# A change to a kernel

A Trainium2 kernel in raw Bass. Each change is traced through the code before it is run; then its result is given, and at the end why.

## The inputs

From the reference program:

~~~python
D_MODEL = 1024
BATCH = 1
SEQ = 256
DEPTH = 2
N_MEM = 256
D_FF = 2816
EPS = 1e-6
GLA_HEADS = 4
GLA_DK = D_MODEL // 2 // GLA_HEADS
GLA_DV = D_MODEL // GLA_HEADS
GLA_GATE_RANK = 16
GLA_GATE_TAU = 16.0
GLA_CHUNK = 64
MLA_HEADS = 8
MLA_Q_RANK = 384
MLA_KV_RANK = 256
MLA_NOPE = 128
MLA_ROPE = 64
MLA_DV = 128
ROPE_BASE = 10000.0
Q_BLOCK = 128
MEM_HEADS = 4
MEM_DH = 128
MEM_Q_WIDTH = MEM_HEADS * MEM_DH
MIX_WIDTH = D_MODEL + MEM_Q_WIDTH
GLA_WIDTHS = (GLA_HEADS * GLA_DK, GLA_HEADS * GLA_DK, GLA_HEADS * GLA_DV,
              GLA_GATE_RANK, GLA_HEADS * GLA_DV, MEM_Q_WIDTH)
GLA_IN = sum(GLA_WIDTHS)
GLA_SPLITS = tuple(int(c) for c in np.cumsum(GLA_WIDTHS)[:-1])
MLA_WIDTHS = (MLA_Q_RANK, MLA_KV_RANK, MLA_ROPE, MEM_Q_WIDTH)
MLA_IN = sum(MLA_WIDTHS)
MLA_SPLITS = tuple(int(c) for c in np.cumsum(MLA_WIDTHS)[:-1])
N_GLA = (DEPTH + 1) // 2
N_MLA = DEPTH // 2
DEPTH_2 = 1
D_MIX = D_MODEL
D_LRU = D_MIX // 2
LRU_HEADS = 8
CONV_WIDTH = 4
LRU_C = 8.0
def setup_inputs(seed=0):
    out = dict(first_inputs(seed))
    for name, value in second_inputs(seed + 1).items():
        if name != "x":
            out[name + "_2"] = value
    return out
def setup_inputs(seed=0):
    import zlib
    import numpy as np
    out = dict(_drawn_inputs(seed))
    spreads = {}
    factors = {'ffn1_norm': 3.083,
     'ffn2_norm': 3.936,
     'mem_norm': 7.709,
     'memq_norm': 8.0,
     'memk_norm': 8.0,
     'gla_out_norm': 4.093,
     'mla_q_norm': 8.0,
     'mla_kv_norm': 8.0,
     'mla_qn_norm': 8.0,
     'mla_qr_norm': 8.0,
     'mla_kn_norm': 8.0,
     'mla_kr_norm': 8.0,
     'norm1_g_2': 4.01,
     'conv_b_2': 3.542,
     'lru_ba_f_2': 29.041,
     'lru_bx_f_2': 27.014,
     'lru_ba_b_2': 33.028,
     'lru_bx_b_2': 21.443,
     'norm2_g_2': 4.974,
     'normf_g_2': 22.856}
    for name, (base, spread) in spreads.items():
        noise = np.random.default_rng([zlib.crc32(name.encode()), seed]).standard_normal(out[name].shape)
        drawn = base * np.exp(spread * noise) if base else spread * noise
        out[name] = __import__('jax').numpy.asarray(drawn.astype(out[name].dtype))
    for name, factor in factors.items():
        out[name] = (out[name] * factor).astype(out[name].dtype)
    return out
~~~

## The kernel

This version passes the check below. Parts that the changes do not touch are left out, as marked.

~~~python
from contextlib import ExitStack
import concourse.bass as bass
from concourse import mybir
import numpy as np
ALU = mybir.AluOpType
ACT = mybir.ActivationFunctionType
AX = mybir.AxisListType
F32 = mybir.dt.float32
F32R = mybir.dt.float32r
BF16 = mybir.dt.bfloat16
I32 = mybir.dt.int32
P = 128
D = 1024
KD = D // P
T = 256
TT = T // P
FF = 2816
EPS = 1e-6
# ... lines 19 to 23 left out
GH, GDK, GDV, GRANK, GC = 4, 128, 256, 16, 64
TAU = 16.0
MH, NOPE, ROPE, MDV = 8, 128, 64, 128
QR, KVR = 384, 256
EH, EDH = 4, 128
MEMW = EH * EDH
CAT = (D + MEMW) // P
DL = 512
CT = DL // P
CONV = 4
LRU_C = 8.0
# ... lines 35 to 41 stand in the diff
MIX_SLOTS = 4
NEG = -1.0e30
VROW = {}
def _pack(names):
    at = 0
    for name, n in names:
        VROW[name] = at
        at += n
    return at
NVA = _pack([("ffn1", 16), ("ffn2", 16), ("mix", 16), ("mem", 16), ("norm1", 8), ("norm2", 8), ("gla_b", 4),
# ... lines 52 to 59 stand in the diff
    i = np.arange(P)
    c[:, C_ID:C_ID + P] = np.eye(P)
    c[:, C_ONES:C_ONES + P] = 1.0
    c[:, C_BLK:C_BLK + P] = (i[:, None] // ROPE) == (i[None, :] // ROPE)
    rot = np.zeros((P, P), np.float32)
    h = ROPE // 2
    for m in range(P):
        if m % ROPE < h:
            rot[m + h, m] = -1.0
        else:
            rot[m - h, m] = 1.0
    c[:, C_ROT:C_ROT + P] = rot
    c[:, C_CAUSAL:C_CAUSAL + P] = np.where(i[None, :] <= i[:, None], 0.0, NEG)
    c[:, C_GMASK:C_GMASK + P] = (i[:, None] // GC == i[None, :] // GC) & (i[:, None] <= i[None, :])
    c[:, C_IOTA:C_IOTA + CAP] = 1.0 + np.arange(CAP)
# ... lines 75 to 80 stand in the diff
    ang = np.arange(T, dtype=np.float32)[:, None] * inv[None, :].astype(np.float32)
    cos, sin = np.cos(ang).T, np.sin(ang).T
    return np.concatenate([np.tile(cos, (4, 1)), np.tile(sin, (4, 1))], axis=1).astype(np.float32)
def fourier_constants():
    n = np.arange(P)
    wd = 2 * np.pi * ((n[:, None] * n[None, :]) % P) / P
    s = np.arange(T)
    ws = 2 * np.pi * ((s[:, None] * s[None, :]) % T) / T
    scale = 1.0 / np.sqrt(T * P)
    cs = np.cos(ws).reshape(TT, P, T).transpose(1, 0, 2).reshape(P, TT * T)
    ss = -np.sin(ws).reshape(TT, P, T).transpose(1, 0, 2).reshape(P, TT * T)
    return np.concatenate([np.cos(wd) * scale, np.sin(wd) * scale, cs, ss], axis=1).astype(np.float32)
def program(nc, A, out):
    ctx = ExitStack()
    with ctx:
        def sem(name):
            return ctx.enter_context(nc.semaphore(name))
# ... lines 98 to 112 left out
        xT = words(KD * T).rearrange("p (k t) -> p k t", k=KD)
        xn = words(TT * D).rearrange("p (t d) -> p t d", t=TT)
# ... lines 115 to 120 left out
        cst = words(NCONST)
        ident, ones = cst[:, C_ID:C_ID + P], cst[:, C_ONES:C_ONES + P]
        blk, rotm = cst[:, C_BLK:C_BLK + P], cst[:, C_ROT:C_ROT + P]
        causal, gmask = cst[:, C_CAUSAL:C_CAUSAL + P], cst[:, C_GMASK:C_GMASK + P].bitcast(I32)
        mean = cst[:, C_MEAN:C_MEAN + P]
        iota, pidx, epsc = cst[:, C_IOTA:C_IOTA + CAP], cst[:, C_PIDX:C_PIDX + 1], cst[:, C_EPS:C_EPS + 1]
        vec = words(NVA + NVB)
        lam8 = words(8)
        small = words(256)
        rrow = words(T)
        x = xnT.rearrange("p k t -> p (k t)").rearrange("p (t d) -> p t d", t=TT)
        sq = xn.rearrange("p t d -> p (t d)")
        xs = sq.rearrange("p (k t) -> p k t", k=KD)
        up_sb = sq[:, 2 * T:4 * T].rearrange("p (j t) -> p j t", j=2)
        rcol = small[:, 28:30]
# ... lines 136 to 148 left out
        def vcol(name, i=0):
            base = VROW[name] + (NVA if name in ("ba_f", "bx_f", "lam_f", "ba_b", "bx_b", "lam_b") else 0)
            return vec[:, base + i:base + i + 1]
        ps = ctx.enter_context(nc.psum_tensor("ps", [P, 8, HALF], F32))
# ... lines 153 to 180 left out
        router_loaded = sem("router_loaded")
# ... lines 182 to 205 left out
        tile_done = sem("tile_done")
        act_out = sem("act_out")
        dve_out = sem("dve_out")
        act_chain = sem("act_chain")
        dve_chain = sem("dve_chain")
# ... lines 211 to 213 left out
        y_bank = sem("y_bank")
        nsq_done = sem("nsq_done")
        sum_done = sem("sum_done")
        rsum_done = sem("rsum_done")
        r_root = sem("r_root")
        r_done = sem("r_done")
# ... lines 220 to 225 stand in the diff
        memT_done = sem("memT_done")
        stored = sem("stored")
        vec_loaded = sem("vec_loaded")
        zero_ready = sem("zero_ready")
        mem_ssq = sem("mem_ssq")
        mem_n = sem("mem_n")
# ... lines 232 to 268 left out
        r_aff = sem("r_aff")
# ... lines 270 to 293 left out
        def plan(name, bnk, eng):
            count[eng] += 1
            where[name] = (len(order), bnk, eng, count[eng])
            order.append(name)
        def done(name):
            return where[name][0] + 1
        def out_of(name):
            _, _, eng, n = where[name]
            return (act_out if eng == "act" else dve_out), n
        def tbank(name):
            return bank(where[name][1])
# ... lines 305 to 364 left out
        for nms, eng in ([(f"qn{2 * pr}", f"qn{2 * pr + 1}", f"qr{pr}"), "both"] for pr in range(MH // 2)):
# ... lines 366 to 412 left out
        for i in range(1, CT):
            plan(f"fo{i}", g % 8, "dve")
            g += 1
        for i in range(CT):
            for t in range(TT):
                plan(f"fa{i}{t}", g % 8, "dve")
# ... lines 419 to 426 stand in the diff
        plan("xr2", 6, "act")
        plan("xr3", 7, "act")
        plan("slt", 2, "dve")
        plan("cum", 3, "dve")
        prev, seen = {}, {}
        for name in order:
            b = where[name][1]
            prev[name] = seen.get(b)
            seen[b] = name
# ... lines 436 to 451 left out
        def mix_slot_free(eng, n):
# ... lines 453 to 474 left out
            eng.wait_ge(tile_done, done(task))
# ... lines 476 to 513 left out
        def mix_hi_part(key):
            kind, i = hi_home[split_no[key]]
            return sq if kind == "squares" else slot(i) if kind == "ring" else view(i, SLOT)
        def view(off, n):
            assert off + n <= ARENA
            return arena[:, off:off + n]
        def flat(ap):
            return ap.rearrange("p a b -> p (a b)")
        def v3(off, a, b):
            return view(off, a * b).rearrange("p (a b) -> p a b", a=a)
        xT_lo = v3(6160, KD, T)
        hid_lo = view(8208, 4 * CW).rearrange("p (b j t) -> p b j t", b=2, j=2)
        PAR = (0, 0, 1, 1)
        def w_hi(f, b, i):
            return view((9232, 0)[1 - b if f == 3 else b] + i * SLOT, SLOT)
# ... lines 529 to 541 left out
        al_T = view(17408, T)
        alow_w = view(17664, KD * GRANK).rearrange("p (k c) -> p k c", k=KD)
        alow_hi = view(18048, KD * GRANK).rearrange("p (k c) -> p k c", k=KD)
        alpha_w = view(8208, GH * GDK)
# ... lines 546 to 551 left out
        gout = view(17792, GDV)
        resetm = memT.rearrange("p k t -> p (k t)")[:, 0:GH * T]
        cq, ckv, krt = v3(9216, 3, T), v3(9984, 2, T), view(10496, T)
        qn_T, qr_T = v3(10752, MH, T), v3(12800, MH // 2, T)
        kn_T = v3(13824, MH, T)
        rope_t = view(17424, 2 * T)
# ... lines 558 to 561 left out
        ul = view(8208, CT * 260).rearrange("p (c t) -> p c t", c=CT)
# ... lines 563 to 565 left out
        fab = view(12320, 8 * T).rearrange("p (i t c) -> p i t c", i=CT, t=TT)
        fc = view(14368, NFOUR)
        lw = view(16252, 16 * P).rearrange("p (m c n) -> p m c n", m=4, c=CT)
        esilu, ehid, ehT = [flat(memhat)[:, i * HALF:(i + 1) * HALF] for i in range(3)]
        xe = flat(memhat)[:, 3 * HALF:3 * HALF + KD * CAP].rearrange("p (k s) -> p k s", k=KD)
        eout = flat(xT)[:, 0:2 * HALF].rearrange("p (h n) -> p h n", h=2)
        E0 = 8 * SLOT
        aff = v3(E0, TT, NE)
        slot_rows = v3(E0 + 32, TT, NE + 1)
        S1 = v3(E0 + 72, TT, CAP)
# ... lines 576 to 586 stand in the diff
            if isinstance(c, int) and c < 2 and f != 2:
                if f:
                    eng.wait_ge(used, NCH * f)
            else:
                eng.wait_ge(used, NCH * f + c - 1)
        def filled(f, c, b):
# ... lines 593 to 601 left out
        def _(sp):
            def w8(w, c0, n):
                return w.rearrange("(k p) n -> p k n", p=P)[:, :, c0:c0 + n]
            def gu_loads(f, c, b):
                L, second = f // 2, f % 2
                wg, wu = [A[f"ffn{second + 1}_w_{n}"][L] for n in ("gate", "up")]
# ... lines 608 to 614 left out
            def dn_load(f, c, b):
                wd = A[f"ffn{f % 2 + 1}_w_down"][f // 2]
# ... lines 617 to 624 left out
            def ffn_loads(f):
                p = PAR[f]
                if f == 0:
# ... lines 628 to 630 left out
                    sp.dma_start(mem_rows, A["mem"][0].rearrange("(t p) d -> p t d", p=P)).then_inc(mem_loaded, 16)
# ... lines 632 to 639 left out
            def mix_loads(n0, n1):
                for n in range(n0, n1):
# ... lines 642 to 648 left out
                    if what.startswith("memkv"):
                        dst, src = s.rearrange("p (k n) -> p k n", k=KD), w8(A["mem_w_kv"][int(what[-1])], i * CW, CW)
                    elif what == "gla":
                        dst, src = s.rearrange("p (k n) -> p k n", k=KD), w8(A["gla_w_in"][0], i, CW)
                    elif what == "mla":
                        dst, src = s.rearrange("p (k n) -> p k n", k=KD)[:, :, 0:i[1]], w8(A["mla_w_in"][0], i[0], i[1])
                        if i[1] < CW:
                            sp.dma_start(s.rearrange("p (k n) -> p k n", k=KD)[:, :, i[1]:CW],
                                         w8(A["mla_w_in"][0], i[0] + P, ROPE)).then_inc(mix_ready[n % MIX_SLOTS], 16)
                    elif what == "uq":
                        w = s[:, 0:3 * 384].rearrange("p (k n) -> p k n", k=3)
                        parts = [(w[:, :, h * NOPE:(h + 1) * NOPE], h * (NOPE + ROPE), NOPE) for h in range(2)]
                        parts += [(w[:, :, 2 * NOPE + h * ROPE:2 * NOPE + (h + 1) * ROPE], h * (NOPE + ROPE) + NOPE, ROPE)
                                  for h in range(2)]
                        for dst, c, width in parts[:-1]:
# ... lines 664 to 687 left out
            sp.dma_start(ident, A["const"][:, C_ID:C_ID + P]).then_inc(ident_loaded, 16)
            for t in range(TT):
                sp.dma_start(xn[:, t, :], A["x"][0][t * P:(t + 1) * P, :]).then_inc(x_loaded[t], 16)
# ... lines 691 to 694 left out
            sp.dma_start(rope_t, A["rope"]).then_inc(rope_loaded, 16)
# ... lines 696 to 699 left out
            for i, key in enumerate(LATE):
                sp.dma_start(mslot(key).rearrange("p (k n) -> p k n", k=KD), w8(A["w_in_2"], key[1] * CW, CW)).then_inc(late_loaded[i], 16)
            mix_loads(NMLA + 5, len(mix_slots))
            sp.wait_ge(dn_used, NFFN * NCH)
            for i in range(12):
                if i == 0:
                    sp.wait_ge(tile_done, done("fo3"))
                if i == 2:
                    sp.wait_ge(lru_in, 1)
                if i == 3:
                    sp.wait_ge(tile_done, done("fb3"))
# ... lines 711 to 795 left out
        def _(pe):
            def begin(name):
                if prev[name] is not None:
                    pe.wait_ge(*out_of(prev[name]))
            def end(ins):
                ins.then_inc(tile_done, 1)
            def fed(n, b):
                pe.wait_ge(xnT_dve, 4 * n + b + 1)
            def mean_square(n, to):
                pe.wait_ge(sum_done, n + 1)
                return pe.matmul(to[:, 0:T], mean, sq[:, 0:T], start=True, stop=True)
            def zero_y():
                for b in range(4, 8):
                    pe.matmul(bank(b), zero_bf[0:1, 0:P], zero_bf[0:1, :], start=True, stop=False,
                              skip_group_check=True)
            def ffn(f):
# ... lines 812 to 817 left out
                def gate_up_first(b):
                    if f:
                        pe.wait_ge(gu_split, NCH * f * 2 + 2)
                    for k in range(KD if f else 0):
                        if k % 2 == 0:
                            fed(n, k // 2)
                        for j in range(2):
                            for i in range(2):
                                y = ps[:, 2 * b + j, i * T:(i + 1) * T]
                                for m, (w_, x_) in enumerate(terms(b, i, j, k)):
                                    ins = pe.matmul(y, w_, x_, start=(k == i == m == 0), stop=(k == KD - 1 and m == 2),
                                                    skip_group_check=True)
# ... lines 830 to 885 left out
            def mem_turn():
                pe.wait_ge(r_done, 1)
# ... lines 888 to 936 left out
            def piece(name):
                _, sq, _, vals, m, _ = pieces[piece_no[name]]
# ... lines 939 to 959 left out
            def head_values(kind, values, h):
# ... lines 961 to 963 left out
                for mt in range(TT):
                    q0 = P if causal_ and mt else 0
                    ins = pe.matmul(tbank(f"{tag}.pv{h}")[:, q0:T], values[:, mt, h * P:(h + 1) * P],
                                    pT[:, h % 2, mt * T + q0:(mt + 1) * T], start=(mt == 0), stop=(mt == 1),
                                    skip_group_check=True)
# ... lines 969 to 1212 left out
            for k in range(KD):
                if k % 2 == 0:
                    fed(6, k // 2)
                for i in range(CT):
# ... lines 1217 to 1221 left out
                    if k == KD - 1:
                        end(ins)
            end(mean_square(6, tbank("R6")))
            def gate_or_four(w, i):
                wt = weights(("win2", (2 if w == "lg" else 4) + i // 2))
                begin(f"{w}{i}")
                end(turned_split(f"{w}{i}", wt, (i % 2) * P, XNT))
# ... lines 1229 to 1232 left out
            for dr in range(2):
                for j, w in enumerate("ri"):
                    for i in range(CT):
                        begin(f"l{w}{dr}{i}")
                        pe.wait_ge(conv_done, i + 1)
                        end(pe.matmul(tbank(f"l{w}{dr}{i}")[:, 0:T], lw[:, 2 * dr + j, i, :], conv[:, i, :],
# ... lines 1239 to 1242 left out
            for i in range(CT):
                pe.wait_ge(*out_of(f"fo{i}"))
                for t in range(TT):
                    begin(f"fa{i}{t}")
                    end(pe.matmul(tbank(f"fa{i}{t}")[:, 0:2 * P], four[:, i, t * P:(t + 1) * P], fc[:, 0:2 * P],
                                  start=True, stop=True))
            for i in range(CT):
                begin(f"fb{i}")
# ... lines 1251 to 1253 left out
                        at = 2 * P + (2 * cs + t) * T
                        ins = pe.matmul(tbank(f"fb{i}")[:, 0:T], fab[:, i, t, cs * P:(cs + 1) * P], fc[:, at:at + T],
                                        start=(cs == 0 and t == 0), stop=(cs == 1 and t == 1))
                end(ins)
            project_out()
            pe.wait_ge(rwg_done, 1)
# ... lines 1260 to 1268 stand in the diff
                for k in range(4):
                    ins = pe.matmul(tbank(f"xr{2 * t + h}")[:, k * P:(k + 1) * P], xT[:, 4 * h + k, t * P:(t + 1) * P],
                                    ident, start=(k == 0), stop=False, skip_group_check=True)
                end(ins)
            def keep_warm(n):
# ... lines 1274 to 1295 stand in the diff
            pe.wait_ge(r_work, 1)
            for t in range(TT):
                ins = pe.transpose(tbank("slt")[:, t * NE:(t + 1) * NE], work[0:NE, t * P:(t + 1) * P],
                                   ident[0:NE, 0:NE])
            end(ins)
            keep_warm(WARM[1])
            begin("cum")
            pe.wait_ge(tri_ready, 1)
            pe.wait_ge(*out_of("slt"))
            for i, (t, m, of) in enumerate(((0, tri, 0), (1, ones, 0), (1, tri, 1))):
                ins = pe.matmul(tbank("cum")[:, t * NE:(t + 1) * NE], m, mask[:, of, :], start=(i == 0), stop=(i != 1),
                                skip_group_check=True)
            end(ins)
            keep_warm(WARM[2])
            for i in range(4):
                pe.wait_ge(*out_of(f"xr{i}"))
            def gather(e, first=False):
                pe.wait_ge(onehot_ready, e + 1)
                for k in range(KD):
                    for t in range(TT):
                        b = bank(2) if first and k >= KD // 2 else bank(1)
                        ins = pe.matmul(b[:, T + k * CAP:T + (k + 1) * CAP], xn[:, t, k * P:(k + 1) * P], S1[:, t, :],
                                        start=(t == 0 and k in (0, KD // 2 if first else 0)), stop=(t == TT - 1),
                                        skip_group_check=True)
# ... lines 1320 to 1322 left out
            def combine(e, h, tiles=range(TT)):
                pe.wait_ge((eo_act, eo_dve)[h], e + 1)
                for t in tiles:
                    ins = pe.matmul(ybank[:, t, h, :], pe_T[:, t, :], eout[:, h, :], start=False, stop=False,
                                    skip_group_check=True)
                    ins.then_inc(y_done if h == 0 or t == 0 else cmb_done, 1)
            def expert(e, n0, q, first=False, third=False):
# ... lines 1330 to 1337 left out
                for i in range(8):
                    half = i // 4
# ... lines 1340 to 1348 left out
                    for kk in range(2):
                        k = 2 * (i % 4) + kk
                        for j in range(NJ):
                            ins = pe.matmul(ps[j * CAP:(j + 1) * CAP, half, :], xe[:, k, :],
# ... lines 1353 to 1400 left out
        def _(act):
            chain = [0]
            def link(ins):
                chain[0] += 1
                ins.then_inc(act_chain, 1)
                act.wait_ge(act_chain, chain[0])
# ... lines 1407 to 1415 left out
            def squares(b):
                act.activation(sq[:, b * 2 * T:(b + 1) * 2 * T], flat(xT[:, 2 * b:2 * b + 2, :]),
                               ACT.Square).then_inc(nsq_done, 1)
            def root(of):
                act.activation(rrow, of, ACT.Sqrt, bias=epsc).then_inc(r_root, 1)
# ... lines 1421 to 1452 left out
            def ffn(f):
# ... lines 1454 to 1457 left out
                if f == 0:
                    act.wait_ge(mem_loaded, 16)
                    for t in range(TT):
                        act.activation(memT[:, 4 * t:4 * t + 4, :], mem_rows[:, t, :], ACT.Square,
                                       accum_out=small[:, 18 + t:19 + t]).then_inc(mem_ssq, 1)
# ... lines 1463 to 1465 left out
                if f == 0:
                    act.wait_ge(mem_ssq, 2)
                    act.activation(small[:, 18:20], small[:, 18:20], ACT.Sqrt, bias=epsc, scale=1.0 / D).then_inc(mem_ssq, 1)
# ... lines 1469 to 1491 left out
            def evac(name, dst, src=None, func=ACT.Copy, **kw):
                if where[name][2] != "act":
                    return
                act.wait_ge(tile_done, done(name))
                src = tbank(name)[:, 0:T] if src is None else src
                act.activation(dst, src, func, **kw).then_inc(act_out, 1)
            def mem_kv(L, n):
                for h in range(EH):
# ... lines 1500 to 1502 left out
                    if h == 2:
                        act.wait_ge(tile_done, done(f"R{n}"))
# ... lines 1505 to 1510 left out
            def piece_squares(name):
                i = piece_no[name]
                _, sq, _, vals, _, _ = pieces[i]
                if i >= 2:
                    act.wait_ge(tile_done, done(pieces[i - 2][0]))
# ... lines 1516 to 1526 left out
            def piece_root(name):
# ... lines 1528 to 1530 left out
                act.activation(rs[:, 0:n], rs[:, 0:n], ACT.Exp, scale=-0.5).then_inc(rs_done, 1)
# ... lines 1532 to 1541 left out
            def head_exp(kind, i):
                tag, n, causal_, _, at, before = kind
                act.wait_ge(mx_done, before + i + 1)
                for t in range(TT):
                    m = (t + 1) * P if causal_ else T
                    ins = act.activation(pp[:, i % 4, t, 0:m], tbank(f"{tag}.sc{i}")[:, t * T:t * T + m], ACT.Exp,
                                         bias=stat(at, i, 0)[:, t:t + 1], accum_out=stat(at, i, 4)[:, t:t + 1])
                ins.then_inc(act_out, 1)
            def head_copy(kind, h):
                tag, n, causal_, _, at, before = kind
                act.wait_ge(tile_done, done(f"{tag}.tr{h}"))
# ... lines 1553 to 1569 left out
            act.dma_start(vec, A["vecs"][:, 0:NVA + NVB]).then_inc(vec_loaded, 16)
# ... lines 1571 to 1581 left out
            act.dma_start(cst[:, P:NCONST], A["const"][:, P:NCONST]).then_inc(const_loaded, 16)
            act.dma_start(alow_w, A["vecs"][:, NVA + NVB:NVEC].rearrange("p (k c) -> p k c", k=KD)).then_inc(alow_loaded, 16)
# ... lines 1584 to 1589 left out
            act.dma_start(alpha_w[0:GRANK, :], A["gla_w_alpha"][0]).then_inc(alpha_loaded, 16)
            act.dma_start(gout, A["gla_out_norm"][0].partition_broadcast(P)).then_inc(gout_loaded, 16)
# ... lines 1592 to 1606 left out
            act.activation(small[:, 20:28], lam8, ACT.Exp, scale=-1.0).then_inc(lam_exp, 1)
            act.activation(bcum, bcum, ACT.Ln, bias=1.0).then_inc(g_ln, 1)
            split_ahead(("gla", 1024 + CW))
            act.wait_ge(g_diff, 2)
            act.activation(qi, bcum, ACT.Exp, scale=1.0 / TAU).then_inc(g_exp, 1)
            act.activation(qe, gt1, ACT.Exp, scale=1.0 / TAU).then_inc(g_exp, 1)
            act.activation(ke, gt1, ACT.Exp, scale=-1.0 / TAU).then_inc(g_exp, 1)
            act.wait_ge(g_diff, 3)
            act.activation(kdec, kdec, ACT.Exp, scale=1.0 / TAU).then_inc(g_exp, 1)
# ... lines 1616 to 1637 left out
            def gla_squares():
                for t in range(TT):
                    for h in range(GH):
# ... lines 1641 to 1643 left out
                        act.activation(gt1[:, h, :], o_rows[:, t, h * GDV:(h + 1) * GDV], ACT.Square,
                                       accum_out=small[:, 32 + 4 * t + h:33 + 4 * t + h]).then_inc(go_ssq, 1)
            def gla_root():
                act.wait_ge(go_ssq, TT * GH)
                act.activation(small[:, 32:40], small[:, 32:40], ACT.Sqrt, bias=epsc, scale=1.0 / GDV).then_inc(go_ssq, 1)
# ... lines 1649 to 1733 left out
            cat_part(1, 5, "m.pv7")
            for s in WOUT[1][:-2]:
                split_ahead(("wout1", s))
            act.wait_ge(wout_used, CAT // 2 + 1)
            split_gu(3, 0, 1)
            feed(5)
# ... lines 1740 to 1746 stand in the diff
                split_mix(("win2", i))
            act.activation(small[:, 46:47], epsc, ACT.Sqrt)
            evac("R6", rrow, func=ACT.Sqrt, bias=epsc)
            for s in WOUT2[:3]:
                split_mix(("wout2", s))
            for dr in range(2):
                r_, i_, a_, b_ = lru_bufs(dr)
                for w, buf, bias in (("r", r_, "ba"), ("i", i_, "bx")):
                    for i in range(CT):
                        evac(f"l{w}{dr}{i}", buf[:, i, :], func=ACT.Sigmoid, bias=vcol(f"{bias}_{'fb'[dr]}", i))
            act.wait_ge(lam_done, 1)
            for dr in range(2):
                r_, i_, a_, b_ = lru_bufs(dr)
                act.wait_ge(*out_of(f"lr{dr}3"))
                for i in range(CT):
                    ins = act.activation(a_[:, i, :], r_[:, i, :], ACT.Exp, scale=lam8[:, 4 * dr + i:4 * dr + i + 1])
            link(ins)
            for dr in range(2):
                r_, i_, a_, b_ = lru_bufs(dr)
                for i in range(CT):
                    ins = act.activation(r_[:, i, :], r_[:, i, :], ACT.Tanh, scale=lam8[:, 4 * dr + i:4 * dr + i + 1])
                ins.then_inc(l_exp, 1)
            def lru_root(dr):
                b_ = lru_bufs(dr)[3]
                act.wait_ge(l_m2, dr + 1)
                act.activation(b_, b_, ACT.Sqrt, scale=-1.0).then_inc(l_root, 1)
# ... lines 1773 to 1776 left out
            act.activation(small[:, 46:47], epsc, ACT.Sqrt)
            for i in range(CT):
                evac(f"fb{i}", hi(mixH)[:, CT + i, :])
                if i == 0:
                    lru_root(1)
            split_mix(("wout2", WOUT2[3]))
# ... lines 1783 to 1793 stand in the diff
                by_k = xn[:, i // 2, :].rearrange("t (k c) -> t k c", k=KD)[:, :, (i % 2) * P // 2:(i % 2 + 1) * P // 2]
                evac(f"xr{i}", by_k, tbank(f"xr{i}").rearrange("t (c k) -> t k c", k=KD),
                     scale=rcol[:, i // 2:i // 2 + 1])
            def expert(e, first):
                act.wait_ge(moe_used, 12 * e + 4)
                act.activation(esilu, bank(0), ACT.Silu).then_inc(es_done, 1)
# ... lines 1800 to 1806 left out
            with act.Fori(1, NE) as e:
                expert(e, False)
            act.activation(small[:, 46:47], epsc, ACT.Sqrt)
            for n, (h, t) in enumerate((h, t) for h in range(2) for t in range(TT)):
                act.wait_ge(*((cmb_done, NE) if h and t else (y_done, 3 * NE - 2 + n)))
                act.activation(xn[:, t, h * HALF:(h + 1) * HALF], ybank[:, t, h, :], ACT.Square,
                               accum_out=small[:, 16 + 2 * h + t:17 + 2 * h + t]).then_inc(ssq_done, 1)
                if h:
                    act.wait_ge(ssq_done, n + 1)
                    act.wait_ge(bias_done, t + 1)
                    ssq = small[:, 18 + t:19 + t]
                    act.activation(ssq, ssq, ACT.Sqrt, bias=small[:, 16 + t:17 + t], scale=1.0 / D).then_inc(root_done, 1)
            for t in range(TT):
                act.wait_ge(z_done, t + 1)
                act.wait_ge(r_done, NFFN + 3 + t)
                act.activation(xn[:, t, 0:HALF], xn[:, t, 0:HALF], ACT.Copy, scale=small[:, 18 + t:19 + t]).then_inc(out_act, 1)
        @block.vector
        def _(dve):
            chain = [0]
            def link(ins):
                chain[0] += 1
                ins.then_inc(dve_chain, 1)
                dve.wait_ge(dve_chain, chain[0])
# ... lines 1830 to 1836 left out
            def take(n, b, factor):
                xs_, y_ = xT[:, 2 * b:2 * b + 2, :], ps[:, 4 + b, :].rearrange("p (k t) -> p k t", k=2)
                if n == 0:
                    dve.wait_ge(x_turned, b + 1)
                    dve.tensor_copy(xs_, y_).then_inc(x_ready, 1)
                else:
                    dve.wait_ge(*y_waits(n)[b])
                    dve.scalar_tensor_tensor(out=xs_, in0=y_, scalar=factor, in1=xs_, op0=ALU.mult,
                                             op1=ALU.add).then_inc(x_ready, 1)
            def feed(n, factor):
                for b in range(4):
                    take(n, b, factor)
                    if b:
                        low(n, b - 1, xT)
                low(n, 3, xT)
            def inverse(n):
                dve.wait_ge(r_root, n + 1)
                return dve.reciprocal(rrow, rrow)
            def normed(n):
                inverse(n).then_inc(dve_out, 1)
                dve.wait_ge(*out_of(f"R{n}"))
                for b in range(4):
                    dve.tensor_tensor(xs[:, 2 * b:2 * b + 2, :], xT[:, 2 * b:2 * b + 2, :],
                                      rrow.unsqueeze(1).broadcast_to([P, 2, T]), ALU.mult).then_inc(xs_done, 1)
# ... lines 1861 to 1899 left out
            def ffn(f):
# ... lines 1901 to 1904 left out
                inverse(n).then_inc(r_done, 1)
                dve.wait_ge(r_done, f + 1)
# ... lines 1907 to 1948 left out
            def evac(name, dst, src=None):
                if where[name][2] != "dve":
                    return
                dve.wait_ge(tile_done, done(name))
                dve.tensor_copy(dst, tbank(name)[:, 0:T] if src is None else src).then_inc(dve_out, 1)
# ... lines 1954 to 1973 left out
            def head_max(kind, i):
                tag, n, causal_, cat0, at, before = kind
                bk = tbank(f"{tag}.sc{i}")
                dve.wait_ge(tile_done, done(f"{tag}.sc{i}"))
                if causal_:
# ... lines 1979 to 1981 left out
                    dve.tensor_reduce(stat(at, i, 0)[:, 1:2], bk[:, T:2 * T], AX.X, ALU.max, negate=True).then_inc(mx_done, 1)
                else:
                    dve.tensor_reduce(stat(at, i, 0), bk.rearrange("p (a c) -> p a c", c=T), AX.X, ALU.max,
                                      negate=True).then_inc(mx_done, 1)
# ... lines 1986 to 2026 left out
            for h in range(GH):
                name = f"la{h}"
                if where[name][2] == "dve":
                    dve.wait_ge(tile_done, done(name))
                    dve.tensor_scalar(gt1[:, h, :], tbank(name)[:, 0:T], vcol("gla_b", h), None,
                                      ALU.add).then_inc(dve_out, 1)
# ... lines 2033 to 2051 left out
            scale = float(GDK) ** -0.5
# ... lines 2053 to 2074 left out
            for t in range(TT):
                dve.wait_ge(tile_done, done(f"gs{t}"))
                dve.copy_predicated(s_T[:, t], gmask.unsqueeze(1).broadcast_to([P, GH, P]),
                                    tbank(f"gs{t}").rearrange("p (h c) -> p h c", h=GH)).then_inc(dve_out, 1)
            def states(n):
                for hp in range(2):
                    name = f"u{n}{hp}"
                    dve.wait_ge(tile_done, done(name))
# ... lines 2083 to 2092 left out
                    ins.then_inc(dve_out, 1)
# ... lines 2094 to 2152 left out
            def squares(name):
# ... lines 2154 to 2157 left out
                dve.wait_ge(tile_done, done(pieces[i - 2][0]))
# ... lines 2159 to 2176 left out
            def turn_k():
                dve.wait_ge(rope_loaded, 16)
                dve.wait_ge(tile_done, done("rkr"))
                dve.tensor_tensor(tmp[:, 0, 0:T], tbank("rkr")[:, 0:T], sin, ALU.mult).then_inc(dve_out, 1)
                link(dve.tensor_tensor(krt, krt, cos, ALU.mult))
                dve.wait_ge(*out_of("rkr"))
                dve.tensor_tensor(krt, krt, tmp[:, 0, 0:T], ALU.add).then_inc(rope_done, 1)
            def turn_q(p):
# ... lines 2185 to 2187 left out
                dve.wait_ge(tile_done, done(f"rq{p}"))
                dve.tensor_tensor(tp, tbank(f"rq{p}").rearrange("p (h t) -> p h t", h=2),
                                  sin.unsqueeze(1).broadcast_to([P, 2, T]), ALU.mult).then_inc(dve_out, 1)
                link(dve.tensor_tensor(q2, q2, cos.unsqueeze(1).broadcast_to([P, 2, T]), ALU.mult))
                dve.wait_ge(*out_of(f"rq{p}"))
                dve.tensor_tensor(q2, q2, tp, ALU.add).then_inc(rope_done, 1)
# ... lines 2194 to 2249 left out
            def scaled(name, dst):
                dve.wait_ge(tile_done, done(name))
                dve.tensor_tensor(dst, tbank(name)[:, 0:T], rrow, ALU.mult).then_inc(dve_out, 1)
            def convolve(i):
                dve.wait_ge(*out_of(f"lx{i}"))
                c = conv[:, i, :]
                link(dve.tensor_scalar(c, ul[:, i, 0:T], vcol("conv_w", i), vcol("conv_b", i), ALU.mult, ALU.add))
                for k in range(1, CONV):
                    ins = dve.scalar_tensor_tensor(out=c, in0=ul[:, i, k:k + T], scalar=vcol("conv_w", 4 * k + i), in1=c,
                                                   op0=ALU.mult, op1=ALU.add)
                    if k < CONV - 1:
                        link(ins)
# ... lines 2262 to 2268 left out
            def one_minus_square(dr):
# ... lines 2270 to 2273 left out
                link(dve.tensor_tensor(flat(b_), flat(a_), flat(a_), ALU.mult))
                dve.scalar_tensor_tensor(out=flat(b_), in0=flat(b_), scalar=1.0, in1=flat(r_), op0=ALU.add,
                                         op1=ALU.mult).then_inc(l_m2, 1)
            def recurrence(dr):
# ... lines 2278 to 2280 left out
                link(dve.tensor_tensor(flat(b_), flat(b_), flat(i_), ALU.mult))
                if dr:
                    four_lows(2, 4)
                for i in range(CT):
# ... lines 2285 to 2289 left out
                    ins = dve.tensor_tensor_scan(o, a1, b1, 0.0, ALU.mult, ALU.add)
                    if i == 0 and not dr:
                        ins.then_inc(lru_in, 1)
                link(ins)
# ... lines 2294 to 2296 left out
            dve.reciprocal(rrow, rrow).then_inc(r_done, 1)
            dve.wait_ge(r_done, NFFN + 1)
# ... lines 2299 to 2321 left out
            link(dve.tensor_tensor(flat(hf), flat(hf), flat(hb), ALU.add))
            dve.wait_ge(gel_done, CT)
            for h in range(2):
                k = slice(2 * h, 2 * h + 2)
                dve.tensor_tensor(gel[:, k, :], hf[:, k, :], gel[:, k, :], ALU.mult).then_inc(lru_full, 1)
            for h in range(2):
                k = slice(2 * h, 2 * h + 2)
                dve.wait_ge(lru_high, h + 1)
# ... lines 2330 to 2355 stand in the diff
            link(dve.reciprocal(small[:, 44:46], small[:, 42:44]))
            dve.tensor_tensor(aff, aff, small[:, 44:46].unsqueeze(2).broadcast_to([P, TT, NE]),
                              ALU.mult).then_inc(r_aff, 1)
            m8 = small[0:NE, 48:56]
            w_, src = work[0:NE, :], tbank("aft")[0:NE, 0:T]
            dve.wait_ge(tile_done, done("aft"))
            for r in range(CAP // 8):
                link(dve.max(m8, src))
                ins = dve.match_replace(w_, m8, src, -1.0)
                if r == 0:
                    ins.then_inc(dve_out, 1)
                    dve.wait_ge(*out_of("aft"))
                elif r < CAP // 8 - 1:
                    link(ins)
# ... lines 2370 to 2372 left out
            dve.wait_ge(tile_done, done("slt"))
            dve.tensor_scalar(flat(mask), tbank("slt")[:, 0:TT * NE], -1.0, None, ALU.is_equal).then_inc(dve_out, 1)
            dve.wait_ge(*out_of("slt"))
            dve.wait_ge(tile_done, done("cum"))
            dve.scalar_tensor_tensor(out=slot_rows[:, :, 0:NE], in0=tbank("cum")[:, 0:TT * NE].rearrange("p (t e) -> p t e", t=TT),
                                     scalar=1.0, in1=mask, op0=ALU.add, op1=ALU.mult).then_inc(dve_out, 1)
            def tokens(e):
                dve.wait_ge(gx_done, e + 1)
                dve.tensor_tensor(xe, bank(1)[:, T:2 * T].rearrange("p (k s) -> p k s", k=KD),
                                  gain2.unsqueeze(2).broadcast_to([P, KD, CAP]), ALU.mult).then_inc(xe_ready, 1)
            def onehot(e):
                dve.tensor_tensor(S1, slot_rows[:, :, bass.ds(e, 1)].broadcast_to([P, TT, CAP]),
                                  iota.unsqueeze(1).broadcast_to([P, TT, CAP]), ALU.is_equal).then_inc(onehot_ready, 1)
# ... lines 2386 to 2408 left out
            dve.tensor_tensor(xe[:, 0:KD // 2, :], bank(1)[:, T:T + T // 2].rearrange("p (k s) -> p k s", s=CAP),
                              gain2[:, 0:KD // 2].unsqueeze(2).broadcast_to([P, KD // 2, CAP]), ALU.mult).then_inc(xe_half, 1)
            dve.wait_ge(gx_done, 1)
            dve.tensor_tensor(xe[:, KD // 2:KD, :], bank(2)[:, T + T // 2:2 * T].rearrange("p (k s) -> p k s", s=CAP),
                              gain2[:, KD // 2:KD].unsqueeze(2).broadcast_to([P, KD // 2, CAP]),
# ... lines 2414 to 2419 left out
            for t in range(TT):
                dve.wait_ge(ssq_done, t + 1)
                dve.tensor_scalar(small[:, 16 + t:17 + t], small[:, 16 + t:17 + t], 1.0 / D, EPS, ALU.mult,
                                  ALU.add).then_inc(bias_done, 1)
                dve.tensor_tensor(xn[:, t, 0:HALF], ybank[:, t, 0, :], normf[:, 0:HALF], ALU.mult).then_inc(z_done, 1)
            for t in range(TT):
                root = small[:, 18 + t:19 + t]
                dve.wait_ge(root_done, t + 1)
                dve.reciprocal(root, root).then_inc(r_done, 1)
                dve.wait_ge(r_done, NFFN + 3 + t)
                dve.scalar_tensor_tensor(out=xn[:, t, HALF:D], in0=ybank[:, t, 1, :], scalar=root, in1=normf[:, HALF:D],
                                         op0=ALU.mult, op1=ALU.mult).then_inc(out_done, 1)
        @block.gpsimd
        def _(pool):
# ... lines 2434 to 2447 left out
            def norm_sum(n):
                for b in range(1, 4):
                    pool.wait_ge(nsq_done, 4 * n + b + 1)
                    pool_link(pool.tensor_tensor(sq[:, 0:2 * T], sq[:, 0:2 * T], sq[:, 2 * b * T:2 * (b + 1) * T], ALU.add))
                pool.tensor_tensor(sq[:, 0:T], sq[:, 0:T], sq[:, T:2 * T], ALU.add).then_inc(sum_done, 1)
# ... lines 2453 to 2462 left out
            for name, n, size in (("memq", 2, EDH), ("qn", 1, NOPE + ROPE), ("qr", 1, NOPE + ROPE)):
                cols = vec[:, VROW[name]:VROW[name] + n]
# ... lines 2465 to 2467 left out
            pool.wait_ge(tile_done, done("mv0.11"))
# ... lines 2469 to 2479 left out
            ins.then_inc(rg_done, 1)
            split_mix(("wout0", WOUT[0][0]))
            norm_sum(2)
            mem_gain(1)
            norm_sum(3)
            norm_sum(4)
# ... lines 2486 to 2491 stand in the diff
                for h in range(2):
                    src = A[name].rearrange("(c h) i j -> h i c j", h=2)[h]
                    pool.dma_start(lw[64 * h:64 * (h + 1), m, :, 64 * h:64 * (h + 1)], src).then_inc(lw_loaded, 16)
            pool.wait_ge(x_ready, 28)
            norm_sum(6)
            pool.memset(ul[:, :, 0:2], 0.0).then_inc(upad, 1)
            pool.memset(ul[:, :, 2 + T:4 + T], 0.0).then_inc(upad, 1)
            for i in range(CT):
                pool.wait_ge(conv_done, i + 1)
            for dr in range(2):
                i_ = lru_bufs(dr)[1]
# ... lines 2503 to 2510 stand in the diff
                    ins = pool.tensor_tensor(sge[:, t, :].rearrange("p (j s) -> p j s", s=CAP),
                                             S1[:, t, :].unsqueeze(1).broadcast_to([P, NJ, CAP]),
                                             aff[:, t, bass.ds(e, 1)].unsqueeze(2).broadcast_to([P, NJ, CAP]), ALU.mult)
                ins.then_inc(sge_ready, 1)
            gates(0)
            with pool.Fori(1, NE) as e:
                pool.wait_ge(tr_done, 2 * e)
                gates(e)
def vectors(v):
# ... lines 2520 to 2523 left out
    top += [np.concatenate([v[k], v[k]], axis=1) for k in ("mla_kr_norm", "mla_qr_norm")]
# ... lines 2525 to 2527 left out
    return np.ascontiguousarray(np.concatenate([np.concatenate(top).T, low_rank], axis=1))
# ... lines 2529 to 2536 left out
w_router_2 w_gate_2 w_up_2 w_down_2 normf_g_2""".split()
def kernel(**inputs):
# ... lines 2539 to 2545 left out
    host.update(const=constants(), rope=rope_constants(), four=fourier_constants(), vecs=vectors(host))
# ... lines 2547 to 2551 left out
    out = nc.dram_tensor("out_0", (1, T, D), F32, kind="ExternalOutput").ap()
# ... lines 2553 to 2555 left out
~~~

## The check

Each version is built for the chip and then run in the instruction-level simulator with its race detector on. The run must end, and the outputs must be finite and agree with the reference within bounds. A version can fail by a data race, a semaphore race, a deadlock, NaN or inf, wrong values, a read of memory that it has not written, or a refusal by the build. The simulator fills memory that was never written with NaN and refuses most reads of bytes that still belong to an earlier tile. The race detector takes semaphore waits and drains, with what follows from them, as order. Queue order serves between TensorE's matmuls and transposes, except in the row-tile case below; on another engine it does not order a compute instruction's write after an earlier compute instruction's read, whatever the distance. It also counts as data races, when nothing orders them, two engines on one PSUM bank and 32-partition quadrant, reads included; two matmuls from different row tiles of one tiling mode into one bank and quadrant; and two Pool instructions in which different Q7 cores both read or both write the same 16 partitions, the cores being counted from each operand's start partition. A wait on an engine's compute instruction covers its earlier compute instructions. Most reads of SBUF or PSUM bytes last written under another tensor's name are refused, padding included.

## Change 1, to the kernel above

~~~diff
--- before.py
+++ after.py
@@ -35,7 +35,7 @@
 NE, CAP, FE = 16, 32, 2048
 WIDES = 10
 RING = 9
-WARM = (4, 2, 3)
+WARM = (8, 2, 3)
 NJ = P // CAP
 SLOT = 2048
 FFN_SLOTS = 6
@@ -52,8 +52,8 @@
              ("memq", 2), ("memk", 2), ("mlaq", 3), ("mlakv", 2), ("qn", 1), ("kn", 1), ("kr", 1), ("qr", 1),
              ("conv_w", 16), ("conv_b", 4)])
 NVB = _pack([("ba_f", 4), ("ba_b", 4), ("bx_f", 4), ("bx_b", 4), ("lam_f", 4), ("lam_b", 4)])
-C_ID, C_ONES, C_BLK, C_ROT, C_CAUSAL, C_GMASK, C_IOTA, C_PIDX, C_EPS, C_MEAN = 0, 128, 256, 384, 512, 640, 768, 800, 801, 802
-NCONST = 930
+C_ID, C_ONES, C_BLK, C_ROT, C_CAUSAL, C_GMASK, C_IOTA, C_PIDX, C_EPS, C_MEAN, C_SEL, C_PART = 0, 128, 256, 384, 512, 640, 768, 800, 801, 802, 930, 947
+NCONST = 979
 NFOUR = 256 + 2 * T + 2 * T
 def constants():
     c = np.zeros((P, NCONST), np.float32)
@@ -75,6 +75,8 @@
     c[:, C_PIDX] = 1.0 + i % CAP
     c[:, C_EPS] = EPS
     c[:, C_MEAN:C_MEAN + P] = 1.0 / D
+    c[:, C_SEL:C_SEL + NE + 1] = (i % CAP)[:, None] == np.arange(NE + 1)[None, :]
+    c[:, C_PART + NE] = 1.0 / D
     return c
 def rope_constants():
     inv = (np.float32(1.0) / (np.float32(10000.0) ** (np.arange(0, ROPE, 2, dtype=np.float32) / np.float32(ROPE))))
@@ -220,6 +222,9 @@
         xs_done = sem("xs_done")
         x_turned = sem("x_turned")
         rwg_done = sem("rwg_done")
+        rw_zero = sem("rw_zero")
+        r_eps = sem("r_eps")
+        mhalf_set = sem("mhalf_set")
         gel_done = sem("gel_done")
         xnT_act = sem("xnT_act")
         xnT_dve = sem("xnT_dve")
@@ -419,8 +424,8 @@
                 g += 1
         for i in range(CT):
             plan(f"fb{i}", i, "act")
-        plan("R7", 3, "act")
         plan("lo", 0, "dve")
+        plan("ls", 3, "dve")
         plan("xr0", 4, "act")
         plan("aft", 1, "dve")
         plan("xr1", 5, "act")
@@ -576,11 +581,14 @@
         sge = v3(E0 + 136, TT, P)
         pe_T = v3(E0 + 392, TT, P)
         work = view(E0 + 648, T)
+        parts = view(E0 + 648, T)
         mask = v3(E0 + 904, TT, NE)
         tri = view(E0 + 936, P)
-        rw = blk.rearrange("p (k e) -> p k e", k=KD)
+        rw = cst[:, C_BLK:C_BLK + 2 * P].rearrange("p (k e) -> p k e", k=KD)
+        sel, mean_part = cst[:, C_SEL:C_SEL + NE + 1], cst[:, C_PART:C_PART + CAP]
         normf = flat(memT)[:, D:2 * D]
-        gain2 = rotm[:, 0:KD]
+        gain2 = small[:, 240:240 + KD]
+        mhalf = small[:, 248:248 + TT]
         mem_rows = slot(8).rearrange("p (t d) -> p t d", t=TT)
         block = ctx.enter_context(nc.Block())
         def after(eng, used, f, c):
@@ -1260,9 +1268,15 @@
             def logits(b):
                 pe.wait_ge(x_ready, 4 * 7 + b + 1)
                 for k in (2 * b, 2 * b + 1):
-                    for t in range(TT):
-                        ins = pe.matmul(tbank("lo")[:, t * NE:(t + 1) * NE], xT[:, k, t * P:(t + 1) * P], rw[:, k, :],
-                                        start=(k == t == 0), stop=(k == KD - 1), skip_group_check=True)
+                    g = k % 4 * CAP
+                    pe.matmul(tbank("lo")[g:g + CAP, 0:T], rw[:, k, :], xT[:, k, :], start=(k < 4), stop=False,
+                              skip_group_check=True)
+            def mean_squares(b):
+                pe.wait_ge(nsq_done, 4 * 7 + b + 1)
+                for k in (2 * b, 2 * b + 1):
+                    g = k % 4 * CAP
+                    ins = pe.matmul(tbank("lo")[g:g + CAP, 0:T], mean_part, sq[:, k * T:(k + 1) * T], start=False,
+                                    stop=(k >= 4), skip_group_check=True)
                 return ins
             def rows_back(t, h):
                 begin(f"xr{2 * t + h}")
@@ -1274,22 +1288,26 @@
                 for _ in range(n):
                     pe.matmul(bank(0)[:, 0:P], ident, ident, start=True, stop=True)
             begin("lo")
-            for b in range(3):
-                logits(b)
-            begin("R7")
-            pe.wait_ge(sum_done, 8)
+            logits(0)
+            logits(1)
+            mean_squares(0)
+            mean_squares(1)
+            logits(2)
+            mean_squares(2)
+            logits(3)
+            end(mean_squares(3))
+            begin("ls")
+            pe.wait_ge(*out_of("lo"))
             for t in range(TT):
-                for half in range(2):
-                    ins = pe.matmul(tbank("R7")[:, t:t + 1], sq[:, half * T + t * P:half * T + (t + 1) * P], mean[:, 0:1],
-                                    start=(t == half == 0), stop=(half == 1), skip_group_check=True)
+                ins = pe.matmul(tbank("ls")[:, t * (NE + 1):(t + 1) * (NE + 1)], parts[:, t * P:(t + 1) * P], sel,
+                                start=(t == 0), stop=True, skip_group_check=True)
             end(ins)
-            end(logits(3))
             rows_back(0, 0)
+            rows_back(0, 1)
             pe.wait_ge(r_aff, 1)
             for t in range(TT):
                 ins = pe.transpose(tbank("aft")[0:NE, t * P:(t + 1) * P], aff[:, t, :], ident)
             end(ins)
-            rows_back(0, 1)
             rows_back(1, 0)
             rows_back(1, 1)
             keep_warm(WARM[0])
@@ -1740,7 +1758,8 @@
             ffn(3)
             feed(6)
             act.dma_start(fc, A["four"]).then_inc(four_loaded, 16)
-            act.dma_start(rw, A["w_router_2"].rearrange("(k p) e -> p k e", p=P)).then_inc(router_loaded, 16)
+            act.wait_ge(rw_zero, 1)
+            act.dma_start(rw[:, :, 0:NE], A["w_router_2"].rearrange("(k p) e -> p k e", p=P)).then_inc(router_loaded, 16)
             act.dma_start(gain2, A["norm2_g_2"].rearrange("(p k) -> p k", k=KD)).then_inc(gain2_loaded, 16)
             act.dma_start(normf, A["normf_g_2"].partition_broadcast(P)).then_inc(normf_loaded, 16)
             for i in range(2, 6):
@@ -1783,11 +1802,11 @@
             for h in range(2):
                 act.wait_ge(lru_full, h + 1)
                 act.activation(hi(mixH)[:, 2 * h:2 * h + 2, :], gel[:, 2 * h:2 * h + 2, :], ACT.Copy).then_inc(lru_high, 1)
+            act.activation(small[:, 46:47], epsc, ACT.Exp)
             feed(7, late=False)
-            evac("R7", rcol, tbank("R7")[:, 0:TT], ACT.Sqrt, bias=epsc)
             act.wait_ge(r_max, 1)
             for t in range(TT):
-                ins = act.activation(aff[:, t, :], tbank("lo")[:, t * NE:(t + 1) * NE], ACT.Exp, scale=rcol[:, t:t + 1],
+                ins = act.activation(aff[:, t, :], tbank("ls")[:, t * (NE + 1):t * (NE + 1) + NE], ACT.Exp, scale=rcol[:, t:t + 1],
                                      bias=small[:, 40 + t:41 + t], accum_out=small[:, 42 + t:43 + t])
             ins.then_inc(r_exp, 1)
             for i in range(4):
@@ -2330,26 +2349,14 @@
                 dve.tensor_tensor(hi(mixT)[:, k, :], gel[:, k, :], as32(mixH)[:, k, :], ALU.subtract).then_inc(lru_out, 1)
             split_mix(("wout2", WOUT2[3]))
             dve.tensor_scalar(tri, causal, -1.0, None, ALU.is_lt).then_inc(tri_ready, 1)
-            def add_squares(b):
-                dve.wait_ge(nsq_done, 4 * 7 + b + 1)
-                ins = dve.tensor_tensor(sq[:, 0:2 * T], sq[:, 0:2 * T], sq[:, 2 * b * T:2 * (b + 1) * T], ALU.add)
-                if b < 3:
-                    link(ins)
-                else:
-                    ins.then_inc(sum_done, 1)
-            take(7, 0, 1.0)
-            take(7, 1, 1.0)
-            take(7, 2, 1.0)
-            add_squares(1)
-            take(7, 3, 1.0)
-            add_squares(2)
-            add_squares(3)
-            dve.wait_ge(*out_of("R7"))
-            dve.reciprocal(rcol, rcol).then_inc(r_done, 1)
-            dve.wait_ge(tile_done, done("lo"))
-            dve.tensor_reduce(small[:, 40:42], tbank("lo")[:, 0:TT * NE].rearrange("p (t e) -> p t e", t=TT), AX.X, ALU.max,
-                              negate=True).then_inc(dve_out, 1)
-            dve.wait_ge(*out_of("lo"))
+            for b in range(4):
+                take(7, b, 1.0)
+            evac("lo", parts)
+            both = tbank("ls")[:, 0:TT * (NE + 1)].rearrange("p (t e) -> p t e", t=TT)
+            dve.wait_ge(tile_done, done("ls"))
+            dve.tensor_scalar(rcol.unsqueeze(2), both[:, :, NE:NE + 1], EPS, None, ALU.add).then_inc(r_eps, 1)
+            dve.tensor_reduce(small[:, 40:42], both[:, :, 0:NE], AX.X, ALU.max, negate=True).then_inc(dve_out, 1)
+            dve.wait_ge(*out_of("ls"))
             dve.wait_ge(r_done, NFFN + 2)
             dve.tensor_tensor(small[:, 40:42], small[:, 40:42], rcol, ALU.mult).then_inc(r_max, 1)
             dve.wait_ge(r_exp, 1)
@@ -2486,6 +2493,7 @@
             split_mix(("wout1", WOUT[1][0]))
             split_mix(("wout1", WOUT[1][1]))
             norm_sum(5)
+            pool.memset(rw, 0.0).then_inc(rw_zero, 1)
             pool.memset(lw.rearrange("p m c n -> p (m c n)"), 0.0).then_inc(lw_zero, 1)
             pool.wait_ge(lw_zero, 1)
             for m, name in enumerate(("lru_wa_f_2", "lru_wx_f_2", "lru_wa_b_2", "lru_wx_b_2")):
@@ -2503,8 +2511,12 @@
                 pool.wait_ge(*out_of(f"li{dr}3"))
                 pool.tensor_tensor(flat(i_), flat(i_), flat(conv), ALU.mult).then_inc(l_ic, 1)
             pool.wait_ge(router_loaded, 16)
-            pool.tensor_tensor(rw, rw, vec[:, VROW["norm2"]:VROW["norm2"] + KD].unsqueeze(2).broadcast_to([P, KD, NE]),
+            pool.tensor_tensor(rw[:, :, 0:NE], rw[:, :, 0:NE], vec[:, VROW["norm2"]:VROW["norm2"] + KD].unsqueeze(2).broadcast_to([P, KD, NE]),
                                ALU.mult).then_inc(rwg_done, 1)
+            pool.memset(mhalf, -0.5).then_inc(mhalf_set, 1)
+            pool.wait_ge(mhalf_set, 1)
+            pool.wait_ge(r_eps, 1)
+            pool.tensor_tensor(rcol, rcol, mhalf, ALU.pow).then_inc(r_done, 1)
             def gates(e):
                 pool.wait_ge(onehot_ready, e + 1)
                 for t in range(TT):
~~~

### Trace

1. The diff, hunk by hunk.
- `WARM[0]` goes from 4 to 8 dummy matmuls on bank 0.
- Constants: `C_SEL` = 930 (17 columns), `C_PART` = 947 (32 columns), `NCONST` = 979.
- New semaphores `rw_zero`, `r_eps`, `mhalf_set`.
- Plan: `R7` (bank 3, act) leaves; `ls` (bank 3, dve) enters after `lo`.
- Views: `parts` on the bytes of `work`; `rw` covers `blk` and `rotm` as [128, 8, 32]; `gain2` moves to `small[:, 240:248]`; `mhalf` is `small[:, 248:250]`.
- PE: `logits` and `mean_squares` write `lo` in four 32-partition column tiles; `ls` sums them with `sel`; `rows_back(0, 1)` moves up.
- ACT: waits on `rw_zero`, loads `rw[:, :, 0:16]`, adds a dummy Exp, reads `ls`.
- DVE: `add_squares` and the reciprocal leave; `evac("lo")`, the EPS add and the max on `ls` enter.
- Pool: memset of `rw`, gain on half of `rw`, memset of `mhalf`, `pow`, increment of `r_done`.

2. Constants. 930 + 17 = 947 and 947 + 32 = 979. `small` has 256 words, so 248:250 is inside. `cst` grows by 49 words; the total cannot be formed from the printed lines.

3. Accumulation in `lo`. For k = 0..7, g = 0, 32, 64, 96, 0, 32, 64, 96. The starts are k = 0..3, one per quadrant, all issued in `logits(0)` and `logits(1)` before any `start=False` matmul. The Trainium skill, "PSUM — Partial Sum Buffer", states that a first matmul clears bits only in the quadrants it writes, so the four groups stay independent. Each quadrant receives two logit matmuls and two square matmuls over columns 0:256. All use the full 128 rows, so they are column tiles of one row tile and queue order serves.

4. Values. `rw` columns 16:32 are zero, so logits fill rows g..g+15; `mean_part` has 1/D in column 16 only, so row g+16 receives the mean square. `sel[i, j]` = (i % 32 == j) adds the four quadrants: columns 0:16 of `ls` are logits and column 16 is the mean square. `ls` t = 0 writes columns 0:17 with the start, t = 1 writes 17:34 onto cleared bits. Then (mean + EPS)^-0.5 equals the earlier Sqrt and reciprocal.

5. Squares. `mean_squares(b)` waits `nsq_done` ≥ 29 + b, the same counts that `add_squares` used, and `squares(b)` writes `sq[:, b*512:(b+1)*512]`, which holds k = 2b and 2b+1. ACT later overwrites these bytes through `xn` in `evac("xr{i}")`, after `done("xr{i}")`, which follows `mean_squares(3)` on the PE. That order holds.

6. Plan order. PE ends: `lo`, `ls`, `xr0`, then now `xr1` (from `rows_back(0, 1)`), then `aft`. The plan still reads `lo`, `ls`, `xr0`, `aft`, `xr1`. Let `done("lo")` = N; then `ls` = N+1, `xr0` = N+2, `aft` = N+3, `xr1` = N+4. Do the increments of `tile_done` match? `rows_back(0, 1)` ends with `end(ins)` and brings `tile_done` to N+3, ahead of `pe.wait_ge(r_aff, 1)` and the transposes. The transposes bring it to N+4. The two numbers are swapped.

7. Consequence on DVE. After `...then_inc(r_aff, 1)`, DVE runs `dve.wait_ge(tile_done, done("aft"))`, which is N+3. That value is reached by the `xr1` matmuls, which depend on no DVE work after `ls`. DVE then issues `dve.max(m8, src)` with `src = tbank("aft")[0:NE, 0:T]`, bank 1, partitions 0:16. The PE transposes into that bank start only on `r_aff` ≥ 1, the increment DVE has just made. Nothing DVE waits on covers the transposes, so the PE write and the DVE read of bank 1, quadrant 0, are unordered. In time the wait is met long before, since `xr1` needs only PE work while DVE passes through `r_eps`, Pool `pow`, `r_max` and `r_exp`. The read meets the old contents of bank 1 (from `fb1`, same tensor `ps`, so written bytes) while the transposes start. This is a data race on every schedule.

8. Consequence on ACT. `evac("xr1")` waits N+4, the transposes, which come after the `xr1` matmuls; the wait is late but sufficient. The transposes need `r_aff`, which needs `r_exp`, issued by ACT before the `xr` loop, so no cycle forms.

9. An earlier suspicion: bank 3 while ACT and DVE both read `ls`. DVE's add and reduce finish before `r_max`: `dve.wait_ge(*out_of("ls"))` precedes the multiply that increments it, and ACT waits `r_max` ≥ 1. `begin("cum")` waits `out_of("ls")`, a DVE count, while ACT reads `ls` later; the PE has passed `r_aff` by then, which follows `r_exp`. Closed.

10. `rcol`. DVE writes it (`r_eps`), Pool waits `r_eps` and `mhalf_set`, rewrites it and increments `r_done` to NFFN + 2; DVE waits that value, ACT follows through `r_max`. The earlier value NFFN + 1 is waited by DVE itself before `r_eps`, and the next increments come at the end, so `r_done` is ordered. All operands start at partition 0. Whether `ALU.pow` is accepted on Pool, the Trainium skill does not say; a build refusal there is possible.

11. `pool.memset(rw, 0.0)` overwrites `blk` and `rotm`, which the PE reads in the second mixer. It follows `norm_sum(5)`, whose waits on `nsq_done` ≥ 22..24 follow ACT's `feed(5)`, downstream of that layer's output projection on the PE; the lines linking them are left out. The router load waits `rw_zero`, Pool waits `router_loaded`, the PE waits `rwg_done`, which closes the rest.

12. `parts` lies at E0 + 648 in the arena. DVE writes it after `done("lo")`, the PE reads it after `out_of("lo")`, and `match_replace` rewrites `work` after DVE's wait on `done("ls")`. `keep_warm` on bank 0 follows the same `out_of("lo")` wait. The `gain2` load into `small[:, 240:248]` may meet `stat` columns; that definition is left out.

13. Removed waits. `sum_done` ≥ 8 leaves with its only increment. DVE's counts shift by one for `ls` and later names; DVE now increments `dve_out` for `lo` and `ls` in plan order, and ACT's count drops `R7` along with its `evac`. The dummy Exp rewrites `small[:, 46:47]`, last written before `link`-free `fb` evacuations, whose `act_out` reaches ACT again only through `lru_full`; this is a lesser, possible hazard of the same kind.

14. Weighing. A refusal of `pow` on Pool would come first but is only possible. The swapped counts of steps 6 and 7 are certain from printed lines: DVE's wait for `aft` is met by `xr1`, and its `max` on bank 1 races with the PE transposes. The forecast is a data race on PSUM bank 1.

Verdict before the run: it fails with a data race (chance of passing: 4 in 100).

### Result

The version failed with a data race.

~~~text
PsumBankConflict: PSUM bank conflict (core 0): PE WRITE(ps) and the earlier DVE READ(ps) both use PSUM bank 1, partitions 0-31, and nothing orders them: the earlier instruction is DVE instruction #840 and engine PE is only synchronized with DVE instructions through #839.
Prior Instruction I-10526 : DVE Max wait:S[tile_done]>=228 out=[dt.float32@keep_set+13464:[[13952, 16], [1, 8]]] in=[dt.float32@ps_set+512:[[4096, 16], [1, 256]]]  update:S[dve_chain]++1
Current Instruction I-7127 :  PE Matmult wait:S[r_aff]>=1 out=[dt.float32@ps_set+512:[[4096, 16], [1, 128]]] in=[dt.float32@keep_set+12288:[[13952, 128], [1, 128]], dt.float32@bulk_set+36864:[[38784, 128], [1, 16]]] start_tensor_calc=True stop_tensor_calc=True is_transpose=True tile_size=(128, 32) tile_position=(0, 0) 
~~~

## Trying a fix

Steps 6 and 7 found it: I-10526, the DVE `Max`, waits `tile_done` >= 228, the N+3 that `xr1` now supplies, and reads bank 1 before I-7127, the PE transpose that `r_aff` >= 1 releases. The plan must list `xr1` before `aft`, which keeps the moved `rows_back(0, 1)`.

~~~diff
--- before.py
+++ after.py
@@ -428,6 +428,6 @@
         plan("ls", 3, "dve")
         plan("xr0", 4, "act")
+        plan("xr1", 5, "act")
         plan("aft", 1, "dve")
-        plan("xr1", 5, "act")
         plan("xr2", 6, "act")
         plan("xr3", 7, "act")
~~~

`done("xr1")` becomes 228 and `done("aft")` 229, matching the PE's ends, so the `Max` waits for both transposes. The banks differ, and each engine's own order is unchanged, so `prev` and the `act_out` and `dve_out` counts stay as they were. DVE had already passed the `pow` result, so Pool accepts it. The remaining risk is a hidden fault later, in the relocated `gain2` or in values; it looks small. Chance of passing: 92 in 100.

The patched version passed the check.

The run confirms the corrected order: the check passed, so it found no later fault, and the outputs, with the relocated `gain2`, are within bounds; the patched version was not run on a chip. The patch cures the fault. It gives up nothing of the change, since `rows_back(0, 1)` stays ahead of the `r_aff` wait, and it adds no wait. The printed plan and ends from `lo` to `cum` show no other place to mend.

## Why change 1 failed

`done(name)` is the position in the plan plus one, while `tile_done` counts the `end(...)` calls in TensorE program order. From the code, the two orders must agree. In the earlier kernel the transposes came between `xr0` and `xr1`, as in the plan, so the same wait covered them.

A chip would be harmed (not run). The `max` can rank the old contents of bank 1. The Trainium skill, "PSUM — Partial Sum Buffer", states that two engines on one bank and quadrant at once raise a collision error and reads go wrong.

The trace in hindsight. Steps 6 and 7 decided it, and they hold.

Step 5 is false in "the same counts that `add_squares` used": `add_squares` ran b = 1..3, counts 30..32; the wait for 29 is new.

Step 10's doubt is settled for the build and the simulator: Pool `pow` was accepted, and the patched version, which keeps it, gave outputs within bounds. Step 13 calls the dummy Exp on `small[:, 46:47]` a possible hazard because the order would come only through `lru_full`. ACT waits for `lru_full` just before that Exp, so such a route would be an order and no hazard. The DVE waits behind `lru_full` are partly left out, "only" was a guess, and the check reported nothing there. Steps 11 and 12 also rested on left-out lines; the patched version keeps that code and passed.

To carry over. Where waits on one counting semaphore are computed from a separate plan list, moving a block that increments it requires listing the increments in the engine's program order against the plan and checking which instruction now meets each wait value.
